# A change to a kernel

A Trainium2 kernel in raw Bass. Each change is traced through the code before it is run; then its result is given, and at the end why.

## The inputs

From the reference program:

~~~python
D_MODEL = 1024
BATCH = 1
SEQ = 1024
DEPTH = 1
CTX_LEN = 256
GRID_W = 64
N_MIXERS = 4
GROUP_WIDTH = D_MODEL // N_MIXERS
HEAD_DIM = 64
N_HEADS = GROUP_WIDTH // HEAD_DIM
CHUNK = 64
CONV_K = 3
GLA_GATE_RANK = 16
GLA_GATE_NORM = 16.0
RWKV_DECAY_RANK = 32
RWKV_A_RANK = 32
RWKV_G_RANK = 64
RWKV_GN_EPS = 64e-5
SSM_STATE = 128
SSM_GROUPS = 2
SSM_HPG = N_HEADS // SSM_GROUPS
SSM_XBC = GROUP_WIDTH + 2 * SSM_GROUPS * SSM_STATE
N_EXPERTS = 64
TOP_K = 8
EXPERT_DIM = 256
SHARED_DIM = 256
ROUTED_SCALE = 2.5
MOE_BLOCK = 128
RMS_EPS = 1e-6
IN_SPLITS = (
    GROUP_WIDTH, GROUP_WIDTH, GROUP_WIDTH, GROUP_WIDTH, GLA_GATE_RANK, GLA_GATE_RANK,
    GROUP_WIDTH, GROUP_WIDTH, GROUP_WIDTH, RWKV_DECAY_RANK, RWKV_DECAY_RANK, RWKV_A_RANK, RWKV_G_RANK,
    GROUP_WIDTH, SSM_XBC, N_HEADS, N_HEADS,
    3 * GROUP_WIDTH, GROUP_WIDTH, N_HEADS, N_HEADS, N_HEADS, N_HEADS,
)
IN_WIDTH = sum(IN_SPLITS)
kernel_name = "hymba_style_bidir_hybrid_moe_block"
~~~

The reference program's inputs, by name, type and shape:

~~~text
x: float32 [1, 1024, 1024]
c: float32 [1, 1024]
ctx: float32 [1, 256, 1024]
c_ctx: float32 [1024]
norm1_g: float32 [1, 1024]
norm2_g: float32 [1, 1024]
w_mod: float32 [1, 1024, 6144]
b_mod: float32 [1, 6144]
w_in: float32 [1, 1024, 4056]
w_out: float32 [1, 1024, 1024]
gla_gate_w2: float32 [1, 2, 16, 256]
gla_gate_b: float32 [1, 2, 256]
gla_norm_g: float32 [1, 256]
rwkv_w_w2: float32 [1, 2, 32, 256]
rwkv_w0: float32 [1, 2, 256]
rwkv_a_w2: float32 [1, 32, 256]
rwkv_a0: float32 [1, 256]
rwkv_g_w2: float32 [1, 64, 256]
rwkv_k_k: float32 [1, 256]
rwkv_k_a: float32 [1, 256]
rwkv_r_k: float32 [1, 4, 64]
rwkv_ln_g: float32 [1, 256]
rwkv_ln_b: float32 [1, 256]
ssm_conv_w: float32 [1, 3, 3, 768]
ssm_conv_b: float32 [1, 768]
ssm_A_log: float32 [1, 2, 4]
ssm_dt_bias: float32 [1, 2, 4]
ssm_D: float32 [1, 4]
ssm_norm_g: float32 [1, 256]
dn_conv_w: float32 [1, 3, 3, 768]
dn_A_log: float32 [1, 2, 4]
dn_dt_bias: float32 [1, 2, 4]
dn_norm_g: float32 [1, 256]
router_w: float32 [1, 1024, 64]
router_bias: float32 [1, 64]
exp_w_gate: float32 [1, 64, 1024, 256]
exp_w_up: float32 [1, 64, 1024, 256]
exp_w_down: float32 [1, 64, 256, 1024]
sh_w_gate: float32 [1, 1024, 256]
sh_w_up: float32 [1, 1024, 256]
sh_w_down: float32 [1, 256, 1024]
final_norm_g: float32 [1024]
~~~

## The kernel

This version passes the check below. Parts that the changes do not touch are left out, as marked.

~~~python
import concourse.bass as bass
from concourse import mybir
from contextlib import ExitStack
F32 = mybir.dt.float32
I32 = mybir.dt.int32
U32 = mybir.dt.uint32
ALU = mybir.AluOpType
ACT = mybir.ActivationFunctionType
AX = mybir.AxisListType
P = 128
D = 1024
KC = D // P
SEQ, CTX = 1024, 256
XT, CT = SEQ // P, CTX // P
NT = XT + CT
TOK = NT * P
GW = 256
NH, HD = 4, 64
GRID = 64
ROWS = SEQ // GRID
RMS_EPS = 1e-6
# ... lines 22 to 32 left out
B_R, B_WL, B_GL = 1056, 1824, 1920
# ... lines 34 to 36 left out
    def __init__(self, arena, at):
        self.arena, self.at = arena, at
# ... lines 39 to 42 left out
        view = self.arena[:, self.at:self.at + n]
# ... lines 44 to 57 left out
    def __init__(self, eng, sem):
        self.eng, self.sem, self.n, self.shift = eng, sem, 0, 0
# ... lines 60 to 72 left out
def over(ap, n):
    return ap.unsqueeze(2).to_broadcast([ap.shape[0], ap.shape[1], n])
def each(ap, n):
    return ap.unsqueeze(1).to_broadcast([ap.shape[0], n, ap.shape[1]])
def rsqrt(nc, chain, x, y, t):
    chain(nc.vector.tensor_scalar(t.bitcast(I32), x.bitcast(I32), 1, None, ALU.arith_shift_right))
    chain(nc.vector.tensor_scalar(y.bitcast(I32), t.bitcast(I32), -1.0, float(0x5f3759df), ALU.mult, ALU.add))
    for _ in range(3):
        chain(nc.vector.tensor_tensor(t, y, y, ALU.mult))
        chain(nc.vector.scalar_tensor_tensor(t, t, -0.5, x, ALU.mult, ALU.mult))
        chain(nc.vector.scalar_tensor_tensor(y, t, 1.5, y, ALU.add, ALU.mult))
class Phase:
    def __init__(self, nc):
        self.nc, self.held = nc, []
    def semaphore(self, name):
        self.held.append(self.nc.alloc_semaphore(name))
        return self.held[-1]
# ... lines 90 to 123 left out
    TT = nc.gpsimd.tensor_tensor
# ... lines 125 to 142 left out
    sem = lambda n: ctx.semaphore(n)
# ... lines 144 to 147 left out
    sq, xn_ready, turned, out = (sem("squares_summed"), sem("xn_ready"), sem("x_turned"),
                                 [sem("h_written_by_act"), sem("h_written_by_dve")])
    rows_done, rows_out, cols_done, cols_out, vch = (
        sem("mod_rows_done"), sem("mod_rows_out"), sem("mod_columns_turned"), sem("mod_columns_out"), sem("front_chain"))
    W = cr.take(2, KC, D)
    X = cr.take(NT, D)
# ... lines 154 to 157 left out
    ss, rs, ri, rt = (cr.take(NT) for _ in range(4))
    junk = k.hT[:, 0, 0:D]
    ps = k.ps
# ... lines 161 to 167 left out
        def _(pool):
            nc.gpsimd.memset(sc, 0.0).then_inc(zeroed, 1)
            constants(nc, k, pool, made, ident_made)
# ... lines 171 to 261 left out
    def __init__(self, nc, k, sem, slots, cr, sections, c, w_mod, bank):
        self.nc, self.k, self.slots, self.sections, self.c, self.bank = nc, k, slots, sections, c, k.ps[bank]
        self.view = w_mod[0].rearrange("(p c) (s n) -> s p c n", c=KC, s=6)
        self.sc, self.cc, self.R = cr.take(KC, 32), cr.take(KC), cr.take(512)
        self.zeroed, self.c_in, self.sc_rdy, self.used = (sem("mod_zeroed"), sem("condition_loaded"),
                                                          sem("condition_silu"), sem("mod_piece_used"))
        self.piece_in = [sem(f"mod_slot{n}_loaded") for n in range(len(slots))]
        self.rows_out = sem("mod_rows_out")
# ... lines 270 to 299 left out
    sem = lambda n: ctx.semaphore("gla_" + n)
# ... lines 301 to 305 left out
    O = W0.rearrange("p (d t) (s n) -> p d (t s) n", d=2, s=2)
    top = cr.at
# ... lines 308 to 310 left out
    S, SM, tmp, tmp2 = cr.take(2, 2, 2 * HD), cr.take(2, 2, HD), cr.take(2, 2, HD), cr.take(2, 2, HD)
    glT, W2 = cr.take(TOK), cr.take(2 * GW)
# ... lines 313 to 316 left out
    pad, next_in = sem("next_dt_w_padded"), sem("next_weights_loaded")
    view = w_in[0].rearrange("(p c) n -> p c n", c=KC)
    LOW = 3
    ROW = 32 * LOW
    wg_in, qk_in, vg_in, w2_in = (sem("low_w_loaded"), [sem(f"qk_w_{c}_loaded") for c in range(KC // 2)],
                                  sem("vg_w_loaded"), sem("gate_w_loaded"))
# ... lines 323 to 330 left out
    cum, exps, scaled, qk_turned, turned_out = (sem("cumulated"), sem("exps"), sem("scaled"), sem("qk_turned"),
                                                sem("qk_turned_out"))
    inner, inner_out = sem("inner_results"), sem("inner_results_out")
    score, update, masked, middle, state, result, result_out, vch = (sem("scores"), sem("updates"), sem("masked"),
                                                                     sem("middle_state"), sem("state"), sem("result"),
                                                                     sem("result_out"), sem("dve_chain"))
# ... lines 337 to 351 left out
        at = GW if (g == 0 and t < CT) else 0
# ... lines 353 to 376 left out
        def _(pool):
            nc.gpsimd.memset(CH, 0.0).then_inc(ch_zero, 1)
            pool.wait_ge(ch_zero, 1)
            nc.gpsimd.tensor_copy(CH[:, 2 * NT - 2:2 * NT], k.blk[64][:, 0:P:64]).then_inc(ch_made, 1)
            nc.gpsimd.memset(S[:, 0], 0.0).then_inc(s_zero, 1)
            pool.wait_ge(done, NPROD)
            nc.gpsimd.memset(next_dt[:, :, 2 * NH:32], 0.0).then_inc(pad, 1)
# ... lines 384 to 447 left out
            def turn(i, d):
                pe.wait_ge(scaled, 2 * i + d + 1)
                for n in range(4):
                    last = nc.tensor.transpose(pt[d][:, n * P:(n + 1) * P], QK[:, i % 2, d, n * P:(n + 1) * P],
                                               k.ident)
                last.then_inc(qk_turned, 1)
# ... lines 454 to 641 left out
    def __init__(self, nc, k, sem, left, gain, cr, mod, b_mod, norm2_g, y_dram):
        self.nc, self.k, self.gain, self.mod, self.b_mod, self.norm2_g, self.y_dram = (nc, k, gain, mod, b_mod,
                                                                                       norm2_g, y_dram)
        self.O, self.G = left
        self.ss, self.rs, self.rt = (cr.take(XT * NH) for _ in range(3))
        self.bcol, self.gcol, self.modc = cr.take(2, KC), cr.take(KC), cr.take(2, KC)
        self.silu, self.ready, self.written, self.turned, self.vec_in = (
            sem("gla_silu"), sem("gla_ready"), sem("gla_written"), sem("mod_columns"), sem("mod_vectors_loaded"))
# ... lines 650 to 653 left out
    def store(self, sp):
        sp.wait_ge(self.ready, 1)
        write_out(sp, self.O[:, 0], self.y_dram, 0, self.written)
# ... lines 657 to 660 left out
    def turn(self, pe, bank):
        pe.wait_ge(self.mod.rows_out, 1)
        for m in range(4):
            last = self.nc.tensor.transpose(bank[:, m * P:(m + 1) * P], self.mod.R[:, m * P:(m + 1) * P], self.k.ident)
        last.then_inc(self.turned, 1)
    def rows(self, dve, chain):
        nc, Y, SQ = self.nc, self.O[:, 0], self.O[:, 1]
# ... lines 668 to 689 left out
def mamba(nc, k, ctx, cr, w_in, conv_w, conv_b, a_log, dt_bias, d_skip, norm_g, y_dram, c, w_mod, b_mod, norm2_g,
          left, high, own, spare, ahead):
    sem = lambda n: ctx.semaphore("ssm_" + n)
# ... lines 693 to 696 left out
    top = cr.at
    cr = Carve(cr.arena, high)
    U = cr.take(6, TOK)
# ... lines 700 to 708 left out
    post = GatedPost(nc, k, sem, left, gla_gain, cr, mod, b_mod, norm2_g, y_dram)
    view = w_in[0].rearrange("(p c) n -> p c n", c=KC)
# ... lines 711 to 714 left out
    taps_turned, taps_out, acc, csilu, tr, t_out, cch = (
        sem("taps_turned"), sem("taps_out"), sem("conv_sum_done"), sem("conv_silu_done"), sem("tile_turned"),
        sem("tile_out"), sem("conv_chain"))
# ... lines 718 to 740 left out
        def _(pool):
            mod.zero(pool)
# ... lines 743 to 810 left out
            def gated(pair):
                act.wait_ge(acc, pair + 1)
                lo = CTX if pair == 2 else 0
                for ct in (2 * pair, 2 * pair + 1):
                    nc.scalar.activation(C[:, ct, lo:], C[:, ct, lo:], ACT.Silu, bias=WC[:, 54 + ct:55 + ct]).then_inc(
                        csilu, 1)
# ... lines 817 to 868 left out
    cr = Carve(cr.arena, top)
    O = cr.take(2, XT, GW)
    top = cr.at
# ... lines 872 to 875 left out
    S, tmp, tmp2 = cr.take(2, GW), cr.take(2, GW), cr.take(2, GW)
    next_gain, next_skip, next_ba, next_w = ahead
    next_pad, next_in = sem("next_ba_w_padded"), sem("next_weights_loaded")
    masks_summed, sums_out, exp_sums, x_scales = (sem("masks_summed"), sem("sums_out"), sem("exp_of_sums"),
                                                  sem("x_scales"))
    sums_done, caps, xe_ready, exps, mixed, outs, closed, s_zero, vch = (
        sem("sums_done"), sem("caps"), sem("xe_ready"), sem("exps"), sem("mixed"), sem("outs_done"),
        sem("closed"), sem("state_zeroed"), sem("dve_chain"))
# ... lines 884 to 902 left out
        def _(pool):
            nc.gpsimd.memset(next_ba[:, :, 16:32], 0.0).then_inc(next_pad, 1)
# ... lines 905 to 1040 left out
class SkipPost:
    def __init__(self, nc, k, sem, left, gain, skip, cr, mod, y_dram):
        self.nc, self.k, self.gain, self.skip, self.mod, self.y_dram = nc, k, gain, skip, mod, y_dram
        self.O, self.T, self.Z = left
        self.SEL = cr.take(2, P)
        self.ss, self.rs, self.rt = (cr.take(XT * 2) for _ in range(3))
        self.sel_zero, self.picks, self.spread, self.added = (sem("picks_zeroed"), sem("picks_made"),
                                                              sem("mod_gates_spread"), sem("mod_gates_added"))
        self.silu, self.skipped, self.ready, self.written = (sem("ssm_silu"), sem("ssm_inputs_read"), sem("ssm_ready"),
                                                             sem("ssm_written"))
# ... lines 1051 to 1057 left out
    def store(self, sp):
        sp.wait_ge(self.ready, 1)
        write_out(sp, self.O[:, 1], self.y_dram, 1, self.written)
# ... lines 1061 to 1068 left out
    def rows(self, dve, chain):
        nc, Y, SQ = self.nc, self.O[:, 1], self.O[:, 0]
# ... lines 1071 to 1090 left out
def half(n):
    return slice(HD * n, HD * n + HD)
# ... lines 1093 to 1097 left out
class Halves:
    def __init__(self, nc, k, cr):
        self.strict, self.causal = cr.take(2, HD), cr.take(2, HD)
        self.b16, self.l32, self.l64, self.ident = (cr.take(HD) for _ in range(4))
# ... lines 1102 to 1112 left out
class Solve:
# ... lines 1114 to 1119 left out
    def __init__(self, nc, sem, cr, consts, banks):
        self.nc, self.c, self.banks = nc, consts, banks
        self.N0, self.N32, self.N64, self.Y = (cr.take(2, 8, HD) for _ in range(4))
        self.M, self.N, self.X, self.T = (cr.take(8, HD) for _ in range(4))
        self.pe_s, self.act_s, self.dve_s = sem("inv_products"), sem("inv_act_copies"), sem("inv_dve_results")
        self.turned, self.begun = sem("inv_first_turned"), sem("inv_first_sum")
# ... lines 1126 to 1196 left out
    def vector(self, dve, what, p):
        Y = self.Y[:, p % 2]
        flat = lambda b: b.rearrange("p x j -> p (x j)")
        turn = lambda dst, src: self.nc.vector.transpose(flat(dst), flat(src))
# ... lines 1201 to 1204 left out
        if what == "turn":
            turn(self.M, self.N0[:, p % 2]).then_inc(self.turned, 1)
            dve.wait_ge(self.turned, p + 1)
            self.nc.vector.tensor_tensor(Y, self.M, each(self.c.ident, 8), ALU.add).then_inc(self.begun, 1)
        elif what in ("square", "fourth"):
            if what == "square":
                dve.wait_ge(self.begun, p + 1)
            for n in range(2):
                self.act_done(dve, p, f"{what}{n}")
                turn(self.M[:, 4 * n:4 * n + 4], self.N[:, 4 * n:4 * n + 4]).then_inc(self.dve_s, 1)
# ... lines 1215 to 1222 left out
        elif what == "t32":
            self.dve_done(dve, p, "y8")
            turn(self.X, Y).then_inc(self.dve_s, 1)
        elif what == "y32":
            add("y32")
            self.dve_done(dve, p, "y32")
            turn(self.X, Y).then_inc(self.dve_s, 1)
        elif what == "y64":
            add("y64")
def convolved(nc, chain, U, C, WC, cts, n_ct, lo):
    grid = lambda buf, ct: buf[:, ct, CTX:].rearrange("p (r c) -> p r c", c=GRID)
    for ct in cts:
        last = nc.vector.tensor_scalar(C[:, ct, lo:], U[:, ct, lo:], WC[:, 4 * n_ct + ct:4 * n_ct + ct + 1], None, ALU.mult)
    chain(last)
    for tap in (0, 1, 2, 3, 5, 6, 7, 8):
# ... lines 1238 to 1248 left out
                last = nc.vector.scalar_tensor_tensor(o, U[:, ct, a + dc:b + dc], w, o, ALU.mult, ALU.add)
        if tap < 8:
# ... lines 1251 to 1258 stand in the diff
    C, ZT = cr.take(6, TOK), cr.take(2, TOK)
    TKV = cr.take(NCH, 4, HD)
# ... lines 1261 to 1263 left out
    cr = Carve(cr.arena, high[0])
    U = cr.take(6, TOK)
    SQ = U
    BAT, ID4 = cr.take(TOK), cr.take(16)
    ssm_gain, ssm_skip, WBA, W = own
    cr = Carve(cr.arena, high[1])
# ... lines 1270 to 1275 left out
    mod = LateModulation(nc, k, sem, [spare.take(2, D) for _ in range(2)], cr, (2, 5), c, w_mod, 6)
    post = SkipPost(nc, k, sem, left, ssm_gain, ssm_skip, cr, mod, y_dram)
    view = w_in[0].rearrange("(p c) n -> p c n", c=KC)
# ... lines 1279 to 1281 left out
    taps_turned, taps_out, acc, silu, ach, vch = (sem("taps_turned"), sem("taps_out"), sem("conv_sum_done"),
                                                  sem("conv_silu_done"), sem("rates_act_chain"), sem("rates_chain"))
    sq, small, grams = sem("squares"), sem("gates_turned"), sem("norms_summed")
    raw, u_rdy, e_rdy, w_rdy, l_rdy, gc_rdy, cum, cum_out, cols, tr = (
# ... lines 1286 to 1294 left out
    with nc.Block() as block:
        @block.sync
        def _(sp):
            mod.condition(sp)
            sp.dma_start(WR[0:TAPS, :], conv_w.rearrange("a kh kw (ct p) -> (a kh kw ct) p", p=P)).then_inc(taps_in, 16)
            sp.dma_start(par[:, 0], dt_bias.rearrange("a d h -> a (d h)").to_broadcast([P, 2 * NH])).then_inc(par_in, 16)
            sp.dma_start(par[:, 1], a_log.rearrange("a d h -> a (d h)").to_broadcast([P, 2 * NH])).then_inc(par_in, 16)
            sp.wait_ge(post.skipped, 1)
# ... lines 1303 to 1308 left out
        def _(pool):
            mod.zero(pool)
            post.picked(pool)
        @block.tensor
        def _(pe):
# ... lines 1314 to 1329 left out
            def turns(kind, n):
# ... lines 1331 to 1340 left out
                for c in range(4):
                    for q in range(2):
                        for a in range(2):
                            r = half(a)
                            to = (c * 2 + q) * HD
# ... lines 1346 to 1412 left out
        def _(act):
            chain = Chain(act, ach)
            def leave(lo, hi):
                for p in range(lo, hi):
                    m, (a, w) = mains[p]
                    act.wait_ge(done, p + 1)
                    dst = U[:, m, a:a + w] if m < 6 else ZT[:, m - 6, a:a + w]
# ... lines 1420 to 1422 left out
            def gated(pair):
# ... lines 1424 to 1467 left out
        def _(dve):
# ... lines 1469 to 1531 left out
            for n in (1, 3, 5, 7, 9):
# ... lines 1533 to 1541 stand in the diff
    MC3 = cr.take(8, HD)
    S, t1, t2, RHS, UU, TQ = (cr.take(4, HD) for _ in range(6))
# ... lines 1544 to 1553 left out
    xs = [(d, u, q) for d in range(2) for u in range(2) for q in range(2)]
    x8 = lambda b: b.rearrange("p (x j) -> p x j", x=8)
# ... lines 1556 to 1561 stand in the diff
                if p >= 1:
                    pe.wait_ge(arg2, p)
# ... lines 1564 to 1726 left out
        def _(dve):
# ... lines 1728 to 1791 left out
            def inverse(what, p):
                if what == "turn":
                    dve.wait_ge(n_off, p + 1)
                inv.vector(dve, what, p)
            weave(PAIRS, DELTA_ORDER, inverse,
                  {"rows": gram_k, "grams": key_grams, "query rows": gram_q, "query grams": query_grams,
# ... lines 1798 to 1805 stand in the diff
            if not 0 <= p + shift < pairs:
                continue
# ... lines 1808 to 1812 left out
DELTA_ORDER = (("square", 0), ("against 0", -1), ("y2", 0), ("solve 0", -1), ("decay 0", -1), ("fourth", 0),
               ("rows", 1), ("result 0", -1), ("y4", 0), ("grams", 1), ("split", 1), ("values", 1),
               ("key terms", 2), ("query terms", 2), ("eighth", 0), ("query rows", 1), ("y8", 0),
               ("against 1", -1), ("t32", 0), ("solve 1", -1), ("decay 1", -1), ("y32", 0), ("result 1", -1), ("turn", 1),
               ("t64", 0), ("query grams", 1), ("y64", 0))
WIDE_ORDER = (("square", 0), ("prepare keys", 1), ("right 0", -1), ("y2", 0), ("prepare queries", 1), ("solve 0", -1),
# ... lines 1819 to 1873 stand in the diff
    free_later = cr.at
    SIG = cr.take(4, TOK)
    CUM = cr.take(4, TOK)
    W = [Carve(cr.arena, cr.at - 4 * TOK).take(KC, 384)]
    WGT = cr.take(TOK)
# ... lines 1879 to 1883 left out
    KZ, KB, TV = cr.take(2, TOK), cr.take(2, TOK), cr.take(NCH, 2, HD)
    top = cr.at
    aT = cr.take(TOK)
# ... lines 1887 to 1900 stand in the diff
        sem("product_done"), sem("product_out"), sem("logits_ready"), sem("sigmoids_out"), sem("squares"),
        sem("square_sums"), sem("norm_logs"), sem("prep_chain"), sem("eps_set"))
    kap, tr, tv_out, cums, decs = (sem("keys_scaled"), sem("v_turned"), sem("v_out"), sem("cumulated"),
# ... lines 1904 to 1907 left out
    mains = [(m, to, span) for m, to in enumerate((2, 3, 4, 5, 0, 1)) for span in (blocks if to >= 2 else late)]
    bank = lambda p: k.ps[(p + 3) % 4]
    K_DONE, V_DONE, GATED = 6, 12, 9
    SQUARES, NORMS, ROOTS, TURNS = 7, 9, 10, 12
# ... lines 1912 to 1919 stand in the diff
            sp.wait_ge(w_zero, 1)
            for d in range(2):
                sp.dma_start(W2[32 * d:32 * d + 32, d * GW:(d + 1) * GW], w_w2[0, d]).then_inc(w2_in, 16)
            for j in range(4):
                sp.dma_start(A2[32 * j:32 * j + 32, :], a_w2[0]).then_inc(a2_in, 16)
            for g in range(6):
                src = w0[0:1, g // 2] if g < 4 else a0
                sp.dma_start(bias[:, g:g + 1], src[0:1, (g % 2) * P:(g % 2 + 1) * P].rearrange("a p -> p a")).then_inc(
                    b_in, 16)
            sp.dma_start(W[1][:, :, 0:P], view[:, :, B_R + 640:B_R + 768]).then_inc(vr_in, 16)
            sp.dma_start(W[1][:, :, P:384], view[:, :, B_R:B_R + GW]).then_inc(vr_in, 16)
# ... lines 1931 to 1939 stand in the diff
                                     stop=(c == KC - 1))
                for c in range(KC):
                    j = slice(32 * (c % 4), 32 * (c % 4) + 32)
                    last = nc.tensor.matmul(k.ps[n][j, 0:w], WL[:, c, P:160], k.hT[:, c, a:a + w], start=(c < 4),
                                            stop=(c >= 4))
                last.then_inc(low_done, 1)
            def logits(n):
                if n == 0:
                    pe.wait_ge(w2_in, 32)
# ... lines 1949 to 1967 stand in the diff
                a, w = blocks[n % 3]
                nc.tensor.matmul(k.ps[4 + n % 4][:, 0:w], k.blk[64], SQ[:, n // 3, a:a + w], start=True,
                                 stop=True).then_inc(ss, 1)
            def turn_v(n):
# ... lines 1972 to 1984 left out
                last.then_inc(tr, 1)
            for p, (m, to, (a, w)) in enumerate(mains):
                if p == 1:
                    pe.wait_ge(a_out, 3)
                if m == 3:
                    pe.wait_ge(vr_in, 32)
                if p >= 4:
                    pe.wait_ge(out, p - 3)
                for c in range(KC):
                    if p == 0 and c % 2 == 0:
                        pe.wait_ge(kv_in[c // 2], 16)
                    last = nc.tensor.matmul(bank(p)[:, 0:w], W[m // 3][:, c, (m % 3) * P:(m % 3 + 1) * P],
                                            k.hT[:, c, a:a + w], start=(c == 0), stop=(c == KC - 1))
                last.then_inc(done, 1)
# ... lines 1999 to 2004 stand in the diff
                for n in (2 * (p - TURNS), 2 * (p - TURNS) + 1):
# ... lines 2006 to 2008 left out
        def _(act):
            for n, (a, w) in enumerate(blocks):
                act.wait_ge(low_done, n + 1)
                nc.scalar.activation(WGT[0:64, a:a + w], k.ps[4 + n][0:64, 0:w], ACT.Tanh).then_inc(tanh, 1)
            for n, (a, w) in enumerate(blocks):
                nc.scalar.activation(WGT[64:P, a:a + w], k.ps[4 + n][64:P, 0:w], ACT.Sigmoid).then_inc(gate_in, 1)
            act.wait_ge(b_in, 96)
# ... lines 2016 to 2028 stand in the diff
                    for q in range(2):
                        last = nc.scalar.activation(SQ[:, q], KZ[:, q], ACT.Square)
                    last.then_inc(sq, 1)
                for n in (2 * (p - ROOTS), 2 * (p - ROOTS) + 1):
                    if 0 <= n < 6:
                        ja, jw = blocks[n % 3]
                        act.wait_ge(ss, n + 1)
                        if n == 0:
                            act.wait_ge(ss, 2)
                        nc.scalar.activation(SQ[:, n // 3, ja:ja + jw], k.ps[4 + n % 4][:, 0:jw], ACT.Ln,
                                             bias=bias[:, 6:7]).then_inc(ln, 1)
                if p == ROOTS + 2:
                    act.wait_ge(ln, 6)
                    nc.scalar.activation(SQ, SQ, ACT.Exp, scale=-0.5).then_inc(ln, 1)
                for n in (2 * (p - TURNS - 1), 2 * (p - TURNS - 1) + 1):
                    if 0 <= n < 4:
                        act.wait_ge(tr, n + 1)
                        nc.scalar.copy(TV[:, 4 * n:4 * n + 4], k.ps[6 + n % 2][:, :].rearrange(
                            "p (c q j) -> p c q j", c=4, q=2)).then_inc(tv_out, 1)
            act.wait_ge(tr, 5)
# ... lines 2049 to 2055 left out
        def _(dve):
            chain = Chain(dve, vch)
# ... lines 2058 to 2063 stand in the diff
                    r = half(a)
                    nc.vector.tensor_copy(H.strict[r, d], k.strict[d][r, r])
# ... lines 2066 to 2068 left out
            for n, (a, w) in enumerate(blocks):
                dve.wait_ge(low_done, n + 1)
                nc.vector.tensor_copy(aT[:, a:a + w], k.ps[n][:, 0:w]).then_inc(a_out, 1)
            chain(nc.vector.memset(M01, 1.0))
# ... lines 2073 to 2078 stand in the diff
            last.then_inc(kap, 1)
            dve.wait_ge(kap, 1)
            dve.wait_ge(sig, len(jobs))
# ... lines 2082 to 2101 left out
    cr = Carve(cr.arena, top)
# ... lines 2103 to 2106 left out
    S, t1 = (lo.take(4, HD) for _ in range(2))
# ... lines 2108 to 2115 left out
    tk_ps, tb_ps, tk, tb, rs, rhs, us, uu, outs, moved, o_done, och = (
# ... lines 2117 to 2130 left out
    with nc.Block() as block:
        @block.tensor
        def _(pe):
# ... lines 2134 to 2140 left out
            def turned(bank, src):
# ... lines 2142 to 2252 left out
        def _(pool):
            def gram_k(p):
                if p >= 2:
                    inv.pe_done(pool, p - 2, "t64")
                pool.wait_ge(n_rdy, p + 1)
                TT = nc.gpsimd.tensor_tensor
                TT(inv.N0[:, p % 2], NF, each(H.b16, 8), ALU.mult)
                TT(inv.N32[:, p % 2], NF, each(H.l32, 8), ALU.mult)
                TT(inv.N64[:, p % 2], NF, each(H.l64, 8), ALU.mult).then_inc(n_off, 1)
            weave(PAIRS, WIDE_ORDER, None, {"gram zb": gram_k})
# ... lines 2263 to 2357 left out
    cr = Carve(cr.arena, free_later)
    SQ, ON = cr.take(2 * XT, 2, HD), cr.take(2 * XT, 2, HD)
    mu, ms, rs_, rt = (cr.take(2 * XT * 2) for _ in range(4))
    RK, YT = cr.take(2, SEQ), cr.take(2, SEQ)
    cr = Carve(cr.arena, top - 3 * 2 * TOK)
    GT, G2 = cr.take(2, SEQ), cr.take(GW)
    wo_in = sem("post_w_out_loaded")
    g2_in, normed, rk_rdy, gate, bonus, tr2, scaled, yr, written, pch = (
        sem("post_g2_loaded"), sem("post_normed"), sem("post_rk_ready"), sem("post_gate"),
        sem("post_bonus"), sem("post_turned"), sem("post_scaled"), sem("post_y_ready"), sem("post_written"),
        sem("post_chain"))
    g_out, b_used = sem("post_gate_out"), sem("post_bonus_added")
    fl = lambda b: b.rearrange("p c q j -> p (c q) j")
# ... lines 2371 to 2373 left out
        def _(sp):
            sp.dma_start(G2[64:P, :], g_w2[0]).then_inc(g2_in, 16)
            for c_ in range(KC):
                sp.dma_start(WO[:, c_], w_out[0, c_ * P:(c_ + 1) * P, :]).then_inc(wo_in, 16)
            for n in range(4):
                q, c = quarter(n)
                sp.wait_ge(yr, n + 1)
                sp.dma_start(yT_dram[q * P:(q + 1) * P, c], YT[:, q, c]).then_inc(written, 16)
            sp.wait_ge(wo_in, 16 * KC)
            sp.wait_ge(written, 64)
        @block.scalar
        def _(act):
            for n in range(4):
                q, c = quarter(n)
                act.wait_ge(gate, n + 1)
                nc.scalar.copy(GT[:, q, c], k.ps[n % 2][:, :]).then_inc(g_out, 1)
            for n in range(4):
                q, c = quarter(n)
                act.wait_ge(tr2, n + 1)
                nc.scalar.activation(YT[:, q, c], k.ps[4 + n % 2][:, :], ACT.Identity, bias=col[:, 4, q:q + 1],
                                     scale=col[:, 3, q:q + 1]).then_inc(scaled, 1)
# ... lines 2395 to 2448 left out
def mixed_out(nc, k, ctx, cr, x, W, y_dram, yT_dram, xn_dram, X1, HT):
    sem = lambda n: ctx.semaphore("mix_" + n)
    y_in, x_in = [sem("y_even"), sem("y_odd")], [sem("x_even"), sem("x_odd")]
    yt, mm, xt = sem("y_turned"), sem("product_done"), sem("xn_turned")
    ya, yd, x1, sq, xn, ha, hd, st, vch = (sem("yT_by_act"), sem("yT_by_dve"), sem("x1_ready"), sem("squares"),
                                           sem("xn_ready"), sem("h_by_act"), sem("h_by_dve"), [sem("xn_even_stored"), sem("xn_odd_stored")],
                                           sem("chain"))
    KY = KC - 4
# ... lines 2457 to 2459 left out
    Y, YT = cr.take(2, KY * P), cr.take(2, KY * P)
# ... lines 2461 to 2468 left out
            def rows(t):
                sp.dma_start(Y[:, t % 2, 0:KY * P], y_dram[t * P:(t + 1) * P, :]).then_inc(y_in[t % 2], 16)
# ... lines 2471 to 2490 left out
            def turn(t):
                pe.wait_ge(y_in[t % 2], 16 * (t // 2 + 1))
                if t >= 1:
                    pe.wait_ge(ya, t)
                    pe.wait_ge(yd, t)
                for c in range(KY):
                    last = nc.tensor.transpose(ps[c // 2][:, (c % 2) * P:(c % 2 + 1) * P],
                                               Y[:, t % 2, c * P:(c + 1) * P], k.ident)
                last.then_inc(yt, 1)
# ... lines 2500 to 2584 left out
def shared_and_route(nc, k, ctx, cr, HT, router_w, router_b, wg, wu, X1, base_dram, hid_dram, DST, WK, TAB, LAST,
# ... lines 2586 to 2603 left out
    M, W, RK, DS, R, SEL, RNK, TOT = (cr.take(XT, NE) for _ in range(8))
# ... lines 2605 to 2620 left out
        def _(pool):
            nc.gpsimd.iota(TK, [[P, XT]], base=0, channel_multiplier=1).then_inc(tok, 1)
            nc.gpsimd.iota(BI, [[P, NTAB]], base=0, channel_multiplier=1).then_inc(tok, 1)
            nc.gpsimd.iota(CI, [[1, P]], base=0, channel_multiplier=0).then_inc(tok, 1)
            nc.gpsimd.memset(IDX, 0).then_inc(cleared, 1)
            pool.wait_ge(tok, 3)
            nc.gpsimd.tensor_copy(TOK_F, TK).then_inc(ids, 1)
            nc.gpsimd.tensor_copy(COUNT, CI).then_inc(ids, 1)
# ... lines 2629 to 2709 left out
            def gated(n):
                f, a = n // 2, (n % 2) * 512
                dve.wait_ge(sil, n + 1)
                TT(HID[:, f, a:a + 512], SG[:, n % 2], ps[2 + 2 * (n % 2)][:, :], ALU.mult).then_inc(hid, 1)
# ... lines 2714 to 2810 left out
    def __init__(self, t, off):
        self.n = t * 2 + off if off else t * 2
        self.half = t + off // 2 if off // 2 else t
        self.q = off % 2
    @classmethod
    def at(cls, n):
        return cls(0, n)
def experts(nc, k, ctx, cr, wg, wu, wd, xn_dram, y_dram, TAB, END, IDX, base_dram, hid_dram, sh_down):
# ... lines 2819 to 2847 left out
    def rows(u):
        at = (u + 1) % SUB * BR
        return slice(at, at + BR)
# ... lines 2851 to 2866 left out
    with nc.Block() as block:
# ... lines 2868 to 2879 left out
            def at(i, n):
                return i * ROUND + n if n else i * ROUND
# ... lines 2882 to 2976 left out
            def turn(b, n=1):
                hold(pe, g_in[b.q], b.half * 16 + 16)
                if n:
                    hold(pe, xa, b.n)
                    hold(pe, xd, b.n)
                for c in range(KC):
                    last = nc.tensor.transpose(ps[c // 4][:, (c % 4) * P:(c % 4 + 1) * P], G[:, b.q, c::KC], k.ident)
                last.then_inc(turned, 1)
# ... lines 2985 to 3051 left out
        def _(act):
# ... lines 3053 to 3061 left out
            def store(b):
                hold(act, dn, b.n + 2)
                hold(act, st[b.q], b.half * 16 + 16)
                nc.scalar.copy(YB[:, b.q, 0:512], ps[6][:, :]).then_inc(ya, 1)
                hold(act, ya, b.n + 2)
                hold(act, yd, b.n + 2)
                act.dma_start(y_dram[bass.ds(b.n * P, P), :], YB[:, b.q]).then_inc(st[b.q], 16)
# ... lines 3069 to 3071 left out
            def low(b, n=1):
# ... lines 3073 to 3078 left out
            def high(b, slot, n=1):
# ... lines 3080 to 3109 left out
        def _(dve):
# ... lines 3111 to 3119 left out
            def gated(b):
                hold(dve, sil, b.n + 1)
                nc.vector.tensor_tensor(H[:, b.q], SG[:, b.q], ps[2 + b.q][:, ED:], ALU.mult).then_inc(hid, 1)
            def store(b):
                hold(dve, dn, b.n + 2)
                hold(dve, st[b.q], b.half * 16 + 16)
                nc.vector.tensor_copy(YB[:, b.q, 512:], ps[7][:, :]).then_inc(yd, 1)
            def low(b, n=1):
# ... lines 3128 to 3134 left out
            def high(b, slots, n=1):
# ... lines 3136 to 3169 left out
def combine(nc, k, ctx, late, arena, DST, WK, y_dram, final_g, out):
# ... lines 3171 to 3173 left out
    NB = 2 * TOPK
    BY_DVE = 4
    BY_PE = TOPK - BY_DVE
    g_in, gain_in = [sem(f"rows_{n}") for n in range(NB)], sem("gain")
    first = sem("first_row_weighted_by_act")
    used, diag, summed, added, vch = (sem("rows_used"), sem("diagonals"), sem("rows_summed_by_pe"),
                                      sem("sums_added"), sem("chain"))
    mix, sq, ready, st = sem("mixed"), sem("squares"), sem("ready"), [sem("even_stored"), sem("odd_stored")]
# ... lines 3182 to 3188 left out
    ss, rs, ri = (cr.take(XT) for _ in range(3))
    rt = cr.take(2)
    ps = k.ps
    with nc.Block() as block:
# ... lines 3193 to 3206 left out
        def _(sp):
            sp.dma_start(FG, final_g.rearrange("(a n) -> a n", a=1).to_broadcast([P, D])).then_inc(gain_in, 16)
            for t in range(XT):
                sp.wait_ge(ready, t + 1)
                sp.dma_start(out[0, t * P:(t + 1) * P, :], OUT[:, t % 2]).then_inc(st[t % 2], 16)
            for s in st:
                sp.wait_ge(s, 16 * (XT // 2))
# ... lines 3214 to 3259 left out
        def _(dve):
# ... lines 3261 to 3281 left out
            def normed(lo, hi):
# ... lines 3283 to 3286 left out
                for t in range(lo, hi):
                    if t >= 2:
                        dve.wait_ge(st[t % 2], 16 * (t // 2))
                    nc.vector.scalar_tensor_tensor(OUT[:, t % 2], X1[t], ri[:, t:t + 1], FG, ALU.mult,
                                                   ALU.mult).then_inc(ready, 1)
            dve.wait_ge(gain_in, 16)
# ... lines 3293 to 3300 left out
def block_kernel(nc, io, out):
    ctx = ExitStack()
    with ctx:
        k = Kernel()
        arena = ctx.enter_context(nc.sbuf_tensor("arena", [P, 52800], F32))
        k.ps = [ctx.enter_context(nc.psum_tensor(f"bank{n}", [P, 512], F32)) for n in range(8)]
        k.ps = [b[:, :] for b in k.ps]
        y_dram = nc.dram_tensor("mixed", (SEQ, 2 * GW), F32, kind="Internal").ap()
        yT_dram = nc.dram_tensor("mixed_turned", (2 * GW, SEQ), F32, kind="Internal").ap()
# ... lines 3310 to 3319 left out
        k.hT = cr.take(KC, TOK)
        free = cr.at
        at = lambda a: Carve(arena, a)
# ... lines 3323 to 3328 stand in the diff
        with Phase(nc) as c:
            left = gla(nc, k, c, at(free), io["w_in"], io["gla_gate_w2"], io["gla_gate_b"], io["gla_norm_g"], for_mamba)
        with Phase(nc) as c:
            left = mamba(nc, k, c, at(free), io["w_in"], io["ssm_conv_w"], io["ssm_conv_b"], io["ssm_A_log"],
                         io["ssm_dt_bias"], io["ssm_D"], io["ssm_norm_g"], y_dram, io["c"], io["w_mod"], io["b_mod"],
# ... lines 3334 to 3345 stand in the diff
        LAST = small.take(2 * NE).bitcast(I32)
        rest = small.at
        X1, HT = small.take(XT, D), small.take(KC, SEQ)
        xn_dram = nc.dram_tensor("normed_rows", (SEQ, D), F32, kind="Internal").ap()
        hid_dram = nc.dram_tensor("shared_hidden", (P, 2 * SEQ), F32, kind="Internal").ap()
        base_dram = nc.dram_tensor("rows_before_experts", (SEQ, D), F32, kind="Internal").ap()
# ... lines 3352 to 3382 left out
~~~

## The check

Each version is built for the chip and then run in the instruction-level simulator with its race detector on. The run must end, and the outputs must be finite and agree with the reference within bounds. A version can fail by a data race, a semaphore race, a deadlock, NaN or inf, wrong values, a read of memory that it has not written, or a refusal by the build. The simulator fills memory that was never written with NaN and refuses most reads of bytes that still belong to an earlier tile. The race detector takes semaphore waits and drains, with what follows from them, as order. Queue order serves between TensorE's matmuls and transposes, except in the row-tile case below; on another engine it does not order a compute instruction's write after an earlier compute instruction's read, whatever the distance. It also counts as data races, when nothing orders them, two engines on one PSUM bank and 32-partition quadrant, reads included; two matmuls from different row tiles of one tiling mode into one bank and quadrant; and two Pool instructions in which different Q7 cores both read or both write the same 16 partitions, the cores being counted from each operand's start partition. A wait on an engine's compute instruction covers its earlier compute instructions. Most reads of SBUF or PSUM bytes last written under another tensor's name are refused, padding included.

## Change 1, to the kernel above

~~~diff
--- before.py
+++ after.py
@@ -1251,8 +1251,8 @@
             chain(last)
     return last
 NCH = 2 * NT
-def deltanet(nc, k, ctx, cr, w_in, conv_w, a_log, dt_bias, norm_g, yT_dram, y_dram, c, w_mod, left, high, own,
-             spare):
+def deltanet(nc, k, ctx, cr, w_in, conv_w, a_log, dt_bias, y_dram, c, w_mod, left, high, own,
+             spare, O, GZ, next_low):
     sem = lambda n: ctx.semaphore("dn_" + n)
     hv = heads
     H = Halves(nc, k, cr)
@@ -1533,9 +1533,7 @@
                 dve.wait_ge(tr, n + 1)
                 nc.vector.tensor_copy(*turned_to(n)).then_inc(t_out[1], 1)
     cr = Carve(cr.arena, keep)
-    O = cr.take(2 * XT, 2, HD)
-    GZ = cr.take(2, SEQ)
-    top = cr.at
+    next_in = sem("next_weights_loaded")
     inv = Solve(nc, sem, cr, H, k.ps[0:3])
     AQ, KD, BV = (cr.take(3, 8, HD) for _ in range(3))
     MC, E, NF = (cr.take(8, HD) for _ in range(3))
@@ -1556,6 +1554,11 @@
     toks = lambda c: slice(c * HD, (c + 1) * HD)
     FIRST = CT
     with nc.Block() as block:
+        @block.sync
+        def _(sp):
+            for at, w, to in ((B_WL, 64, 0), (B_GL, 64, 64), (B_WL + 64, 32, 128)):
+                sp.dma_start(next_low[:, :, to:to + w], view[:, :, at:at + w]).then_inc(next_in, 16)
+            sp.wait_ge(next_in, 48)
         @block.tensor
         def _(pe):
             def rows(p):
@@ -1798,8 +1801,6 @@
                    "against 0": lambda p: against_state(p, 0), "against 1": lambda p: against_state(p, 1),
                    "decay 0": lambda p: decay(p, 0), "decay 1": lambda p: decay(p, 1),
                    "result 0": lambda p: result(p, 0), "result 1": lambda p: result(p, 1)})
-    cr = Carve(cr.arena, top)
-    turned_out(nc, k, ctx, cr, "dn", O, GZ, norm_g, yT_dram)
 def weave(pairs, order, inverse, stages):
     for p in range(-2, pairs + 1):
         for what, shift in order:
@@ -1819,55 +1820,54 @@
               ("fourth", 0), ("gram zb", 1), ("y4", 0), ("result 0", -1), ("gram zk", 1), ("eighth", 0), ("gram rb", 1),
               ("y8", 0), ("gram rk", 1), ("t32", 0), ("right 1", -1), ("y32", 0), ("solve 1", -1), ("turn k", 1),
               ("t64", 0), ("result 1", -1), ("turn b", 1), ("turn", 1), ("exps", 2), ("y64", 0))
-def turned_out(nc, k, ctx, cr, name, O, GZ, norm_g, yT_dram):
-    sem = lambda n: ctx.semaphore(name + "_post_" + n)
-    gain_in, ready, tr, yr, written, vch = (sem("gain_loaded"), sem("normed"), sem("turned"), sem("y_ready"),
-                                            sem("written"), sem("chain"))
-    gain = cr.take(2)
-    SQ, ON = cr.take(2 * XT, 2, HD), cr.take(2 * XT, 2, HD)
-    ss, rs, rt = (cr.take(2 * XT * 2) for _ in range(3))
-    YT = cr.take(2, SEQ)
-    fl = lambda b: b.rearrange("p c q j -> p (c q) j")
-    with nc.Block() as block:
-        @block.sync
-        def _(sp):
-            for q in range(2):
-                sp.dma_start(gain[:, q:q + 1], norm_g[0:1, q * P:(q + 1) * P].rearrange("a p -> p a")).then_inc(
-                    gain_in, 16)
-            for n in range(4):
-                q, h = n // 2, n % 2
-                sp.wait_ge(yr, n + 1)
-                sp.dma_start(yT_dram[q * P:(q + 1) * P, h * 512:(h + 1) * 512], YT[:, q, h * 512:(h + 1) * 512]).then_inc(
-                    written, 16)
-            sp.wait_ge(written, 64)
-        @block.tensor
-        def _(pe):
-            pe.wait_ge(ready, 1)
-            for n in range(4):
-                q, h = n // 2, n % 2
-                for c in range(8):
-                    for a in range(2):
-                        r = half(a)
-                        last = nc.tensor.matmul(k.ps[n][r, c * HD:(c + 1) * HD], ON[r, h * 8 + c, q], k.ident[r, r],
-                                                start=True, stop=True)
-                last.then_inc(tr, 1)
-        @block.vector
-        def _(dve):
-            chain = Chain(dve, vch)
-            TT = nc.vector.tensor_tensor
-            chain(TT(SQ, O, O, ALU.mult))
-            chain(nc.vector.tensor_reduce(ss, fl(SQ), AX.X, ALU.add))
-            chain(nc.vector.tensor_scalar(ss, ss, 1.0 / HD, RMS_EPS, ALU.mult, ALU.add))
-            rsqrt(nc, chain, ss, rs, rt)
-            TT(fl(ON), fl(O), over(rs, HD), ALU.mult).then_inc(ready, 1)
-            dve.wait_ge(gain_in, 32)
-            for n in range(4):
-                q, h = n // 2, n % 2
-                c = slice(h * 512, (h + 1) * 512)
-                dve.wait_ge(tr, n + 1)
-                nc.vector.scalar_tensor_tensor(YT[:, q, c], k.ps[n][:, :], gain[:, q:q + 1], GZ[:, q, c], ALU.mult,
-                                               ALU.mult).then_inc(yr, 1)
-def rwkv(nc, k, ctx, cr, low, w_in, w_w2, w0, a_w2, a0, g_w2, k_k, k_a, r_k, ln_g, ln_b, yT_dram, w_out, WO):
+class TurnedPost:
+    def __init__(self, nc, k, sem, O, GZ, room, cr, norm_g, yT_dram):
+        self.nc, self.k, self.O, self.GZ, self.norm_g, self.yT_dram = nc, k, O, GZ, norm_g, yT_dram
+        self.gain = cr.take(2)
+        self.ss, self.rs, self.rt = (cr.take(2 * XT * 2) for _ in range(3))
+        self.SQ = Carve(cr.arena, room).take(2 * XT, 2, HD)
+        self.YT = Carve(cr.arena, room).take(2, SEQ)
+        self.gain_in, self.ready, self.tr, self.yr, self.written = (
+            sem("dn_gain_loaded"), sem("dn_normed"), sem("dn_turned"), sem("dn_y_ready"), sem("dn_written"))
+    def gains(self, sp):
+        for q in range(2):
+            sp.dma_start(self.gain[:, q:q + 1], self.norm_g[0:1, q * P:(q + 1) * P].rearrange("a p -> p a")).then_inc(
+                self.gain_in, 16)
+    def store(self, sp):
+        for n in range(4):
+            q, c = n // 2, slice((n % 2) * 512, (n % 2 + 1) * 512)
+            sp.wait_ge(self.yr, n + 1)
+            sp.dma_start(self.yT_dram[q * P:(q + 1) * P, c], self.YT[:, q, c]).then_inc(self.written, 16)
+        sp.wait_ge(self.written, 64)
+    def rows(self, dve, chain):
+        nc, O, SQ = self.nc, self.O, self.SQ
+        fl = lambda b: b.rearrange("p c q j -> p (c q) j")
+        chain(nc.vector.tensor_tensor(SQ, O, O, ALU.mult))
+        chain(nc.vector.tensor_reduce(self.ss, fl(SQ), AX.X, ALU.add))
+        chain(nc.vector.tensor_scalar(self.ss, self.ss, 1.0 / HD, RMS_EPS, ALU.mult, ALU.add))
+        rsqrt(nc, chain, self.ss, self.rs, self.rt)
+        nc.vector.tensor_tensor(fl(O), fl(O), over(self.rs, HD), ALU.mult).then_inc(self.ready, 1)
+    def turn(self, pe, n, bank):
+        if n == 0:
+            pe.wait_ge(self.ready, 1)
+        else:
+            pe.wait_ge(self.yr, n)
+        q, h = n // 2, n % 2
+        for c in range(8):
+            for a in range(2):
+                r = half(a)
+                last = self.nc.tensor.matmul(bank[r, c * HD:(c + 1) * HD], self.O[r, h * 8 + c, q], self.k.ident[r, r],
+                                             start=True, stop=True)
+        last.then_inc(self.tr, 1)
+    def gated(self, dve, n, bank):
+        if n == 0:
+            dve.wait_ge(self.gain_in, 32)
+        q, c = n // 2, slice((n % 2) * 512, (n % 2 + 1) * 512)
+        dve.wait_ge(self.tr, n + 1)
+        self.nc.vector.scalar_tensor_tensor(self.YT[:, q, c], bank, self.gain[:, q:q + 1], self.GZ[:, q, c], ALU.mult,
+                                            ALU.mult).then_inc(self.yr, 1)
+def rwkv(nc, k, ctx, cr, low, w_in, w_w2, w0, a_w2, a0, g_w2, k_k, k_a, r_k, ln_g, ln_b, yT_dram, w_out, WO, left,
+         dn_norm_g, dn_yT_dram):
     sem = lambda n: ctx.semaphore("rwkv_" + n)
     DECAY = -(2.718281828459045 ** -0.5)
     RKV = cr.take(6, TOK)
@@ -1887,14 +1887,16 @@
     W.append(cr.take(KC, 384))
     M01 = cr.take(TOK)
     WL = M01.rearrange("p (c n) -> p c n", c=KC)
-    W2, A2 = cr.take(2 * GW), cr.take(GW)
     SQ = cr.take(2, TOK)
+    scratch = Carve(cr.arena, free_later + 4 * TOK + KC * 384)
+    W2, A2 = scratch.take(2 * GW), scratch.take(GW)
+    post = TurnedPost(nc, k, sem, *left, free_later - 6 * TOK, scratch, dn_norm_g, dn_yT_dram)
     R, K, V = RKV[:, 0:2], RKV[:, 2:4], RKV[:, 4:6]
     lo = Carve(cr.arena, low)
     O = lo.take(2 * XT, 2, HD)
     view = w_in[0].rearrange("(p c) n -> p c n", c=KC)
-    wl_in, kv_in, vr_in, w_zero, w2_in, a2_in, v_in, b_in = (
-        sem("low_w_loaded"), [sem(f"kv_w_{c}_loaded") for c in range(KC // 2)], sem("vr_w_loaded"),
+    kv_in, vr_in, w_zero, w2_in, a2_in, v_in, b_in = (
+        [sem(f"kv_w_{c}_loaded") for c in range(KC // 2)], sem("vr_w_loaded"),
         sem("w2_zeroed"), sem("w2_loaded"), sem("a2_loaded"), sem("vectors_loaded"), sem("biases_loaded"))
     low_done, a_out, tanh, gate_in = sem("low_rank_done"), sem("a_low_out"), sem("w_low_out"), sem("g_low_out")
     done, out, mm, sig, sq, ss, ln, vch, eps_set = (
@@ -1912,8 +1914,6 @@
     with nc.Block() as block:
         @block.sync
         def _(sp):
-            for at, w, to in ((B_WL, 64, 0), (B_GL, 64, 64), (B_WL + 64, 32, 128)):
-                sp.dma_start(WL[:, :, to:to + w], view[:, :, at:at + w]).then_inc(wl_in, 16)
             for c in range(KC // 2):
                 cs = slice(2 * c, 2 * c + 2)
                 sp.dma_start(W[0][:, cs], view[:, cs, B_R + GW:B_R + GW + 384]).then_inc(kv_in[c], 16)
@@ -1931,9 +1931,10 @@
             for n, v in enumerate((k_k, k_a, r_k.rearrange("a h d -> a (h d)"), ln_g, ln_b)):
                 for q in range(2):
                     sp.dma_start(col[:, n, q:q + 1], v[0:1, q * P:(q + 1) * P].rearrange("a p -> p a")).then_inc(v_in, 16)
+            post.gains(sp)
+            post.store(sp)
         @block.tensor
         def _(pe):
-            pe.wait_ge(wl_in, 48)
             for n, (a, w) in enumerate(blocks):
                 for c in range(KC):
                     nc.tensor.matmul(k.ps[4 + n][:, 0:w], WL[:, c, 0:P], k.hT[:, c, a:a + w], start=(c == 0),
@@ -1949,19 +1950,20 @@
                     pe.wait_ge(a2_in, 64)
                     pe.wait_ge(tanh, 3)
                     pe.wait_ge(gate_in, 3)
-                if n >= 4:
-                    pe.wait_ge(sig, n - 3)
+                if n >= 3:
+                    pe.wait_ge(sig, n - 2)
                 (g, b), (a, w) = jobs[n], blocks[jobs[n][1]]
                 if g < 4:
-                    ins = nc.tensor.matmul(k.ps[4 + n % 4][:, 0:w], W2[0:64, g * P:(g + 1) * P], WGT[0:64, a:a + w],
+                    ins = nc.tensor.matmul(k.ps[4 + n % 3][:, 0:w], W2[0:64, g * P:(g + 1) * P], WGT[0:64, a:a + w],
                                            start=True, stop=True)
                 else:
-                    ins = nc.tensor.matmul(k.ps[4 + n % 4][:, 0:w], A2[:, (g - 4) * P:(g - 3) * P], aT[:, a:a + w],
+                    ins = nc.tensor.matmul(k.ps[4 + n % 3][:, 0:w], A2[:, (g - 4) * P:(g - 3) * P], aT[:, a:a + w],
                                            start=True, stop=True)
                 ins.then_inc(mm, 1)
             def key_sums(n):
                 if n == 0:
                     pe.wait_ge(sig, len(jobs))
+                    pe.wait_ge(post.yr, 4)
                     pe.wait_ge(sq, 1)
                 if n >= 4:
                     pe.wait_ge(ln, n - 3)
@@ -1999,6 +2001,8 @@
                 for n in (2 * p, 2 * p + 1):
                     if n < len(jobs):
                         logits(n)
+                if p < 4:
+                    post.turn(pe, p, k.ps[7])
                 for n in (2 * (p - NORMS), 2 * (p - NORMS) + 1):
                     if 0 <= n < 6:
                         key_sums(n)
@@ -2016,13 +2020,15 @@
             act.wait_ge(eps_set, 1)
             for p, (m, to, (a, w)) in enumerate(mains):
                 act.wait_ge(done, p + 1)
+                if m == 4:
+                    act.wait_ge(post.written, 64)
                 nc.scalar.copy(RKV[:, to, a:a + w], bank(p)[:, 0:w]).then_inc(out, 1)
                 for n in (2 * p, 2 * p + 1):
                     if n < len(jobs):
                         (g, b), (ja, jw) = jobs[n], blocks[jobs[n][1]]
                         act.wait_ge(mm, n + 1)
                         dst = SIG[:, g, ja:ja + jw] if g < 4 else KB[:, g - 4, ja:ja + jw]
-                        nc.scalar.activation(dst, k.ps[4 + n % 4][:, 0:jw], ACT.Sigmoid,
+                        nc.scalar.activation(dst, k.ps[4 + n % 3][:, 0:jw], ACT.Sigmoid,
                                              bias=bias[:, g:g + 1]).then_inc(sig, 1)
                 if p == SQUARES:
                     act.wait_ge(kap, 1)
@@ -2058,6 +2064,7 @@
             TT, TS, STT = nc.vector.tensor_tensor, nc.vector.tensor_scalar, nc.vector.scalar_tensor_tensor
             nc.vector.memset(W2[0:64, :], 0.0).then_inc(w_zero, 1)
             nc.vector.memset(bias[:, 6:7], 1e-6).then_inc(eps_set, 1)
+            post.rows(dve, chain)
             H.build(nc, k, chain)
             for d in range(2):
                 for a in range(2):
@@ -2073,6 +2080,8 @@
             chain(nc.vector.memset(M01[:, ::HD], 0.0))
             dve.wait_ge(v_in, 160)
             chain(TS(col[:, 5], col[:, 1], -1.0, 1.0, ALU.mult, ALU.add))
+            for n in range(4):
+                post.gated(dve, n, k.ps[7])
             dve.wait_ge(out, K_DONE)
             for q in range(2):
                 last = TS(KZ[:, q], K[:, q], col[:, 0, q:q + 1], None, ALU.mult)
@@ -3323,6 +3332,7 @@
         with Phase(nc) as c:
             front(nc, k, c, at(free), io["x"], io["ctx"], io["c"], io["c_ctx"], io["w_mod"], io["b_mod"],
                   io["norm1_g"])
+        dn_left = at(48704).take(2 * XT, 2, HD), at(50752).take(2, SEQ)
         for_mamba = at(45700).take(GW), at(46008).take(KC, 32), [at(46264).take(KC, 384), at(49336).take(KC, 384)]
         for_deltanet = (at(52310).take(GW), at(52566).take(NH), at(43504).take(KC, 32),
                         [at(43760).take(KC, 384), at(46832).take(KC, 384)])
@@ -3334,12 +3344,13 @@
                          io["norm2_g"], left, 34960, for_mamba, at(25664), for_deltanet)
         with Phase(nc) as c:
             deltanet(nc, k, c, at(free), io["w_in"], io["dn_conv_w"], io["dn_A_log"], io["dn_dt_bias"],
-                     io["dn_norm_g"], yT_dram[GW:], y_dram, io["c"], io["w_mod"], left, (34528, 49904), for_deltanet, at(23616))
+                     y_dram, io["c"], io["w_mod"], left, (34528, 49904), for_deltanet, at(23616),
+                     *dn_left, at(47395).take(KC, 160))
         WO = at(44000).take(KC, D)
         with Phase(nc) as c:
             rwkv(nc, k, c, at(free), keep, io["w_in"], io["rwkv_w_w2"], io["rwkv_w0"], io["rwkv_a_w2"], io["rwkv_a0"],
                  io["rwkv_g_w2"], io["rwkv_k_k"], io["rwkv_k_a"], io["rwkv_r_k"], io["rwkv_ln_g"], io["rwkv_ln_b"],
-                 yT_dram[0:GW], io["w_out"], WO)
+                 yT_dram[0:GW], io["w_out"], WO, dn_left, io["dn_norm_g"], yT_dram[GW:])
         small = Carve(arena, keep)
         DST, WK = small.take(XT, TOPK).bitcast(I32), small.take(XT, TOPK)
         TAB, IDX = small.take(3 * NTAB * P).bitcast(I32), small.take(P).bitcast(I32)
~~~

### Trace

1. The diff in order.
- `deltanet` loses `norm_g` and `yT_dram` and gains `O, GZ, next_low`.
- The local `O` and `GZ` go, so `inv = Solve(...)` and everything after it start 4096 columns lower. `next_in` is added.
- A sync program in deltanet's second block loads `next_low`.
- The call to `turned_out` and the function are removed. `TurnedPost` takes the work over, with five semaphores.
- `rwkv` gains `left, dn_norm_g, dn_yT_dram`. `W2` and `A2` move to `scratch`, `SQ` moves down 768 columns, and `wl_in` goes with its loads and its wait.
- SP gains `post.gains` and `post.store`. PE's logits rotate over banks 4 to 6 and `post.turn` uses bank 7. ACT waits for `post.written` at `m == 4`. DVE gains `post.rows` and `post.gated`.
- `block_kernel` fixes `dn_left` at 48704 and 50752 and `next_low` at 47395.

2. Arguments. After `io["dn_dt_bias"]` the call passes `y_dram`, `io["c"]`, `io["w_mod"]`, `left`, the pair, `for_deltanet`, `at(23616)`, two views and one more. That matches `y_dram, c, w_mod, left, high, own, spare, O, GZ, next_low`. The rwkv call ends `WO, dn_left, io["dn_norm_g"], yT_dram[GW:]`, as its signature does. Binding is correct.

3. Fixed addresses. `O` has 16*2*64 = 2048 columns, 48704 to 50752. `GZ` has 2*1024, 50752 to 52800, exactly the arena's end. `next_low` has 8*160 = 1280, 47395 to 48675. Nothing leaves the arena.

4. Do deltanet's first-block buffers collide with these? The last `own` weight tile is 46832 to 49904 and the gain at 52310 lies inside `GZ`. Both belong to the first block, while the old `O` and `GZ` were allocated only after it, so their writers come in the second block. The new DMA is in the second block too. What is carved from `high[1]` is partly left out, so whether any of it lives on cannot be read.

5. Do second-block buffers reach the fixed ones? The old layout held `O`, `GZ` and the rest within 52800, so the rest now ends at or below 52800 - 4096 = 48704. `O` is safe by that alone. For `next_low` the end must be at or below 47395. The visible takes are 4096+2048 (`Solve`), 4608, 1536, 512 and 1536, together 14336 after `keep`; `keep` and lines 1544 to 1553 are left out. The print leaves this bound open.

6. Is `WL` at 47395? The new rwkv has no load into `WL`, so `M01` must start there. Visible takes ahead of it: 7680 (`RKV`), 5120 (`SIG`), 5120 (`CUM`), 1280 (`WGT`), 2560 for each of `KZ`, `KB` and `TV`, 1280 (`aT`), 3072 (`W[1]`): 31232. `free` and some small takes are left out. `bias[:, 6:7]` shows a seven-column take, which would account for an odd address. The size agrees exactly: `M01` is 1280 = 8*160, viewed `"p (c n) -> p c n"`. Equality cannot be confirmed, and nothing printed contradicts it.

7. The removed wait `pe.wait_ge(wl_in, 48)`. The replacement is `sp.wait_ge(next_in, 48)` in the earlier block: three DMAs of 16 each and no smaller target. The Trainium skill's DMA page says that only the full count means all data landed, and that is the count used. The block ends after SP passes, and rwkv's PE is in a later block. This closes on the block boundary.

8. `scratch` starts at `free_later + 4*TOK + 3072`, inside `CUM` (5120 columns) behind `W[0]`. It holds 512+256+2+96 = 866 of 2048. Could a CUM write hit live data? DVE first passes `dve.wait_ge(kap, 1)`, which covers its own earlier reads of `gain` and `rs`, and `dve.wait_ge(sig, len(jobs))`. Each `sig` follows `mm`, so the reads of `W2` and `A2` are over. With 18 jobs the last come at p = 8, after ACT's wait for `done` 9, so the nine `W[0]` products are over as well. Cumulation itself is in left-out lines after those waits.

9. `room = free_later - 6*TOK` is the start of `RKV`. Post's `SQ` and `YT` share 2048 columns there, inside `RKV[:, 0:2]` (2560). DVE's chained reduce finishes reading `SQ` before `YT` is written, since `ready` and then `tr` come between. ACT writes to = 0 first at m = 4, p = 12, behind `act.wait_ge(post.written, 64)`. That count follows all four `yr`, so DVE's writes and the DMA reads are both over. K and V start at column 2560. No race here.

10. rwkv's `SQ` is now 48675 to 51235, over `O` and the start of `GZ`. Could ACT's squares hit data still being read? They come at p = 7 behind `act.wait_ge(kap, 1)`. DVE issues `kap` after four `gated` calls, each waiting `tr` n+1, so PE has finished with `O`; the wait on `kap` covers DVE's reads of `GZ`. That closes it.

11. Logit banks. Low-rank products use 0 to 2 and 4 to 6; logit 0 waits `tanh` 3 and `gate_in` 3. Logit 3 returns to bank 4 and waits `sig` 1, that is logit 0's read. Logit 10 uses bank 5 after 7 and waits `sig` 8. Logit 17 uses bank 6 after 14 and waits `sig` 15. ACT reads with the same `n % 3`.

12. Bank 7. `turn(0)` waits `ready`; `turn(n)` waits `yr` n, when DVE has read the bank. Mains use banks 3, 0, 1, 2. `key_sums` 3 is the next user of bank 7, and `key_sums(0)` waits `post.yr` 4. The two row tiles of a turn write partitions 0 to 63 and 64 to 127, so different quadrants; the same row tile follows in queue order. `gated` has one PSUM tensor input, `bank`, which is legal for VectorE; GZ is in SBUF.

13. Deadlock? DVE reaches `gated(0)` after `low_done` 3, `v_in` 160 and `gain_in` 32. SP issues these loads after `w_zero`, DVE's first instruction, and before the blocking `post.store`. PE issues `turn(0)` at p = 0; its logits need only ACT. At p = 1 PE waits `a_out` 3 and later `yr` 1, both given by DVE without further PE work. At p = 3 it waits `yr` 3, likewise. DVE then waits `out` 6, which ACT gives at p = 5. ACT's wait at p = 12 needs SP and `yr` 4. No cycle.

14. In-place `fl(O)`: the squares read `O` and are chained before it, and `rs` ends in a chain. `O` and `GZ` were written in deltanet. The matmul now reads the normalised `O`, as `ON` was before. M01's memset follows `low_done` 3, so `WL` has been read.

15. Weighing. Every printed dependency closes. The riskiest new access is PE's unguarded read of `WL`, closed by `sp.wait_ge(next_in, 48)` and the block end, provided that 47395 is M01's start and deltanet's buffers stay below it, which rests on left-out lines. A wrong address would show as wrong values or a race. The forecast is a pass.

Verdict before the run: it passes the check (chance of passing: 83 in 100).

### Result

The version passed the check. It also gave the right result on a Trainium2 chip.

## Why change 1 passed

A near version failed with a data race:

~~~text
RaceCondition: Single-core race (core 0)
WRITE(arena) without proper synchronization with prior op READ(arena) that updates rwkv_dn_written to 16, but this WRITE only waited on rwkv_dn_written >= 0 since its last clear or decrement (304 increments before that are not counted). The prior op is SDMA packets on HWDGE queue of SP (qSPDynamicHW) engines 0,1,2,3,4,5,6,7,8,9,10,11,12,13,14,15 (#126 on engine 0).
[cut]
~~~

From that version to this one:

~~~diff
--- before.py
+++ after.py
@@ -2021,4 +2021,6 @@
             for p, (m, to, (a, w)) in enumerate(mains):
                 act.wait_ge(done, p + 1)
+                if m == 4:
+                    act.wait_ge(post.written, 64)
                 nc.scalar.copy(RKV[:, to, a:a + w], bank(p)[:, 0:w]).then_inc(out, 1)
                 for n in (2 * p, 2 * p + 1):
~~~

The place most easily broken is `YT`. `TurnedPost` puts it at `free_later - 6 * TOK`, which is the start of `RKV`, because `free_later = cr.at` follows `RKV = cr.take(6, TOK)`. Its 2048 columns lie in the 2560 of `RKV[:, 0:2]`. The products with `to` 0 and 1 are m = 4 and 5; ACT copies the first at p = 12. By then SP's stores may still be reading `YT`.

`act.wait_ge(post.written, 64)` at `m == 4` holds the copy until four stores of 16 have landed. Each store follows its `yr`, so DVE's writes are over as well.

The near version lacks those two lines, and its message fits: a WRITE(arena) against a READ(arena) by an SP DMA that "updates rwkv_dn_written to 16", which is the first store, with only `>= 0` waited. The writer is not named; likely it is ACT's `nc.scalar.copy(RKV[:, to, a:a + w], ...)`.

The rule comes from the code's overlap and the message. The Trainium skill's DMA page gives the chip's side: only the full count shows that a DMA has finished. The other new overlaps close on `kap`, `sig`, `tr`, `yr` and the block end.

The trace in hindsight. The forecast was right. Step 9 decided it: it placed `YT` inside `RKV[:, 0:2]`, put the first write at p = 12 and named the wait that the near version lacks. One detail is false: step 13 says that PE's logits need only ACT, but logit 0 also waits for SP's loads, `w2_in` 32 and `a2_in` 64. SP issues them after `w_zero`, DVE's first instruction, so there is still no cycle. The recount agrees: 866 columns of 2048 in `scratch`, 18 logits ending at p = 8, `sig` 1, 8 and 15 for logits 3, 10 and 17, 14336 visible columns in step 5 and 31232 in step 6. Steps 4, 5 and 6 rested on left-out lines, namely `high[1]`'s carve, `keep`, and the start of `M01` at 47395. The pass, with the right result on the chip, speaks for those addresses; the sums themselves remain unprinted.

To carry over. When a post stage is moved to overlap the next phase and its output buffer lies over that phase's destination, find the first write into the overlap. Check that its engine waits for the full completion count of the SP DMAs that read the buffer, or that another engine waits for it and then either a signal that the writer's engine waits for or a block end comes before the write.
